# A change to a kernel

A Trainium2 kernel in Tile. Each change is traced through the code before it is run; then its result is given, and at the end why.

## The inputs

From the reference program:

~~~python
D_MODEL = 1024
BATCH = 1
SEQ = 2048
DEPTH = 1
N_META = 16
BLOCK = 128
PAD = BLOCK - N_META
HEAD_DIM = 64
SB_HEADS = 8
SB_WIDTH = SB_HEADS * HEAD_DIM
SWA_Q_HEADS = 16
SWA_KV_HEADS = 2
SWA_GROUP = SWA_Q_HEADS // SWA_KV_HEADS
SWA_WIDTH = SWA_Q_HEADS * HEAD_DIM
SWA_KV_WIDTH = SWA_KV_HEADS * HEAD_DIM
WINDOW = 128
ROPE_THETA = 10000.0
RMS_EPS = 1e-6
SPLITS = (SB_WIDTH, SB_WIDTH, SB_WIDTH, SWA_WIDTH, SWA_KV_WIDTH, SWA_KV_WIDTH, SB_WIDTH, SWA_WIDTH, D_MODEL, D_MODEL)
IN_COLS = sum(SPLITS)
kernel_name = "hybrid_stickbreak_swa_sink_gated"
_drawn_inputs = setup_inputs
def setup_inputs(seed: int = 0) -> dict:
    key = jax.random.key(seed)
    ks = jax.random.split(key, 10)
    f32 = jnp.float32
    x = jax.random.normal(ks[0], (BATCH, SEQ, D_MODEL), f32)
    meta_tokens = jax.random.normal(ks[1], (N_META, D_MODEL), f32)
    norm_gain = 1.0 + 0.02 * jax.random.normal(ks[2], (DEPTH, D_MODEL), f32)
    w_in = jax.random.normal(ks[3], (DEPTH, D_MODEL, IN_COLS), f32) * D_MODEL ** -0.5
    w_branch_sb = jax.random.normal(ks[4], (DEPTH, SB_WIDTH, D_MODEL), f32) * SB_WIDTH ** -0.5
    w_branch_swa = jax.random.normal(ks[5], (DEPTH, SWA_WIDTH, D_MODEL), f32) * SWA_WIDTH ** -0.5
    w_out = jax.random.normal(ks[6], (DEPTH, D_MODEL, D_MODEL), f32) * D_MODEL ** -0.5
    attn_sinks = jax.random.normal(ks[7], (DEPTH, SWA_Q_HEADS), f32)
    final_norm_gain = 1.0 + 0.02 * jax.random.normal(ks[8], (D_MODEL,), f32)
    return {"x": x, "meta_tokens": meta_tokens, "norm_gain": norm_gain, "w_in": w_in,
            "w_branch_sb": w_branch_sb, "w_branch_swa": w_branch_swa, "w_out": w_out,
            "attn_sinks": attn_sinks, "final_norm_gain": final_norm_gain}
def setup_inputs(seed=0):
    import zlib
    import numpy as np
    out = dict(_drawn_inputs(seed))
    spreads = {}
    factors = {'meta_tokens': 4.942, 'norm_gain': 8.0, 'attn_sinks': 8.0, 'final_norm_gain': 3.0}
    for name, (base, spread) in spreads.items():
        noise = np.random.default_rng([zlib.crc32(name.encode()), seed]).standard_normal(out[name].shape)
        drawn = base * np.exp(spread * noise) if base else spread * noise
        out[name] = __import__('jax').numpy.asarray(drawn.astype(out[name].dtype))
    for name, factor in factors.items():
        out[name] = (out[name] * factor).astype(out[name].dtype)
    return out
~~~

## The kernel

This version passes the check below. Parts that the changes do not touch are left out, as marked.

~~~python
from contextlib import ExitStack
import concourse.bass as bass
import concourse.tile as tile
from concourse import mybir
from concourse._compat import with_exitstack
F32 = mybir.dt.float32
F32R = mybir.dt.float32r
I32 = mybir.dt.int32
BF16 = mybir.dt.bfloat16
AF = mybir.ActivationFunctionType
ALU = mybir.AluOpType
AX = mybir.AxisListType
PSUM = bass.MemoryType.PSUM
DRAM = bass.MemoryType.DRAM
P = 128
D = 1024
KT = D // P
SEQ = 2048
NM = 16
GT = 512
RW = GT + NM
NB = SEQ // P
EPS = 1e-6
LT = 5
REST = ((11, 14), (16, 18))
PLAIN = 18
XS = 4
QB = 4
MID = 3
XP = (3, 7)
HS = True
SR = (1.05, 1.09)
ULAG = 3
AB = 6
QW = 6.0
C_SBQ, C_SBK, C_SBV, C_SWQ, C_SWK, C_SWV, C_SBZ, C_SWZ, C_GSB, C_GSW = (
    0, 512, 1024, 1536, 2560, 2688, 2816, 3328, 4352, 5376)
def f32(ap):
    return ap.bitcast(F32)
@with_exitstack
def tile_kernel(ctx, tc, x, xt, meta, metat, gain, w_in, w_sb, w_sw, w_out, sinks, fgain,
                cost, sint, ident_c, sel_c, out):
    nc = tc.nc
    V, A, G, T = nc.vector, nc.scalar, nc.gpsimd, nc.tensor
    def DMA(dst, src):
        nc.sync.dma_start(*(t.bitcast(F32) if t.dtype == F32R else t for t in (dst, src)))
    ctx.enter_context(tc.manual_schedule(engines={mybir.EngineType.PE}))
    cp = ctx.enter_context(tc.tile_pool(name="const", bufs=1, side="left"))
    dp = ctx.enter_context(tc.tile_pool(name="dram", bufs=1, space=DRAM))
    pp = ctx.enter_context(tc.tile_pool(name="ps", bufs=1, space=PSUM))
    def ps(tag):
        return pp.tile([P, 512], F32, tag=tag, name="ps_" + tag, bufs={"g": 2, "z": 2, "zm": 1, "t": 2, "o": 1}[tag])
    A.preload_act_table_set("natural_log_exp_and_others")
    ident = cp.tile([P, P], F32, name="ident")
    gn = cp.tile([P, KT], F32, name="gn")
    sel = cp.tile([P, 2, P], I32, name="sel")
    skb = cp.tile([P, 16], F32, name="skb")
    def late_consts():
        for i in range(2):
            DMA(sel[:, i, :], sel_c)
        DMA(skb, sinks.to_broadcast([P, 16]))
    vm = cp.tile([P, 4, P], F32R, name="vm")
    wm = [cp.tile([P, GT], F32R, name=f"wm{i}") for i in range(2)]
    vn = cp.tile([P, 4], F32, name="vn")
    vf = cp.tile([P, 16], F32, name="vf")
    mx = cp.tile([P, KT, 48], F32R, name="mx")
    mcs = cp.tile([P, 40], F32, name="mcs")
    for t in (vm, mx):
        V.memset(f32(t), 0.0)
    def dram(name, shape, dt=F32):
        return dp.tile(shape, dt, tag=name, name=name)
# ... lines 72 to 84 left out
    def split(h, l, src):
        if hsplit[0]:
            A.copy(h, src)
        else:
            G.tensor_scalar(h, src, 1.0, 1.0, op0=ALU.mult, op1=ALU.mult)
        (V if vsplit[0] else G).tensor_tensor(l, src, f32(h), op=ALU.subtract)
    def evac_split(h, l, acc, scale=1.0):
        A.activation(h, acc, AF.Copy, scale=scale)
        V.scalar_tensor_tensor(l, acc, scale, f32(h), op0=ALU.mult, op1=ALU.subtract)
    def rsqrt(r, ssq, pool, mid=lambda: None, t=None):
        V.tensor_scalar(ssq, ssq, 1.0 / D, EPS, op0=ALU.mult, op1=ALU.add)
        A.activation(r, ssq, AF.Ln)
        A.activation(r, r, AF.Exp, scale=-0.5)
        mid()
        if t is None:
            t = pool.tile([P, 4], F32, tag="nwt", name="nwt", bufs=2)[:r.shape[0], :r.shape[1]]
        V.tensor_tensor(t, r, r, op=ALU.mult)
        V.tensor_tensor(t, t, ssq, op=ALU.mult)
        V.tensor_scalar(t, t, -0.5, 1.5, op0=ALU.mult, op1=ALU.add)
        V.tensor_tensor(r, r, t, op=ALU.mult)
# ... lines 105 to 119 left out
    def chain(*gens):
        for g in gens:
            yield from g
    def drain(*gens):
        for _ in chain(*gens):
            pass
    wp = ctx.enter_context(tc.tile_pool(name="w", bufs=1, side="right"))
    kept = {}
    put_off, ready = [], {}
    def load(c0, w=w_in):
        raw = wp.tile([P, KT, P], F32, tag="raw", name="raw", bufs=2)[:, :w.shape[2], :]
        DMA(raw, w[c0 // P])
        return raw
    def weights(c0, w=w_in, raw=None, split=split):
# ... lines 134 to 136 left out
        wh, wl = (wp.tile([P, KT, P], F32R, tag=t, name=t, bufs=3)[:, :n, :] for t in ("wh", "wl"))
# ... lines 138 to 142 left out
        raw = load(c0, w) if raw is None else raw
# ... lines 144 to 152 left out
    def rings():
        lp = cst.enter_context(tc.tile_pool(name="cl", bufs=1, side="left"))
        return lambda dt=F32R: lp.tile([P, GT], dt, tag="L", name="ringl", bufs=32)
# ... lines 156 to 172 left out
    def finish(ringl, osw, first):
        cp = cst.enter_context(tc.tile_pool(name="wb", bufs=1, side="right"))
        banks = iter(range(1 << 30))
        def bank():
            return ps("gzt"[next(banks) % 3])
        def ringr(n, dt=F32R):
            return cp.tile([P, GT], dt, tag=f"R{n}", name="ringr", bufs=16)
        def small(tag, bufs):
            return cp.tile([P, GT], F32, tag=tag, name=tag, bufs=bufs)
        fg = cp.tile([P, D], F32, name="fg")
        DMA(fg, fgain.to_broadcast([P, D]))
        small("gt", 3), ringr(0), ringr(1)
        cp.tile([P, 48], F32, name="padr")
        def project(acc, ws, ox):
            nk = len(ox)
            for k in range(nk):
                (wh, wl), (h, l) = ws, ox[k]
                T.matmul(acc, lhsT=wh[:, k, :], rhs=h, start=k == 0, stop=False)
                T.matmul(acc, lhsT=wh[:, k, :], rhs=l, start=False, stop=False)
                T.matmul(acc, lhsT=wl[:, k, :], rhs=h, start=False, stop=k == nk - 1)
        for half, groups in enumerate(halves):
            part, merged, wo = {}, {}, {}
            def out_weights(k, ch):
                raw = small("a", AB)
                DMA(raw, w_out[0, k * P:(k + 1) * P, ch * GT:(ch + 1) * GT])
                h, l = wo[k, ch] = ringr(ch), ringr(ch)
                A.copy(h, raw)
                V.tensor_tensor(l, raw, f32(h), op=ALU.subtract)
# ... lines 201 to 228 left out
            for g in groups:
                for ts_ in ((0, 1, 2), (3,)) if g == groups[0] else ((0, 1), (2, 3)):
                    res, ssq = {}, {}
                    end = (half, g, ts_[-1]) == (1, groups[1], 3)
                    for ch in range(2):
                        cs = slice(ch * GT, (ch + 1) * GT)
                        for t in ts_:
                            row = g * GT + t * P
                            if ch == 0:
                                res[t] = cp.tile([P, D], F32, tag="xr", name="res", bufs=3)
# ... lines 239 to 248 left out
                            sq = cp.tile([P, GT], mybir.dt.bfloat16, tag="a", name="sq", bufs=AB)
                            if ch == 0:
                                ssq[t] = cp.tile([P, 2], F32, tag="ssq", name="ssq2", bufs=4)
# ... lines 252 to 255 left out
                            if end and t == 3:
                                V.tensor_tensor(r, r, fg[:, cs], op=ALU.mult)
                                if ch == 0:
                                    s0 = cp.tile([P, 1], F32, tag="rs", name="rs2", bufs=4)
                                    V.tensor_scalar(s0, ssq[t][:, 0:1], 1.0 / D, EPS, op0=ALU.mult, op1=ALU.add)
                    for t in ts_:
                        row = g * GT + t * P
                        if end and t == 3:
                            s1 = ssq[t][:, 1:2]
                            rs, u = (cp.tile([P, 1], F32, tag="rs", name="rs2", bufs=4) for _ in range(2))
# ... lines 266 to 278 left out
                        rs = cp.tile([P, 1], F32, tag="rs", name="rs2", bufs=4)
# ... lines 280 to 289 left out
    xp = fst.enter_context(tc.tile_pool(name="x", bufs=1, side="right"))
    tp = fst.enter_context(tc.tile_pool(name="tmp", bufs=1, side="right"))
    xh, xl = {}, {}
    def tmp(dt=F32, rows=P):
        return tp.tile([rows, GT], dt, tag="tmp", name="tmp", bufs=7)
    def ring_x(dt=F32):
        return tp.tile([P, GT], dt, tag="xs", name="xs", bufs=XS)
    def sums():
        return tp.tile([P, 2, 4], F32, tag="ssq", name="ssq", bufs=3)
    def squares(src, rows, n):
        ssq = sums()
        for i in range(n):
            for f in range(2):
                t = ring_x()
                DMA(t[:rows], src[i * rows:(i + 1) * rows, f * GT:(f + 1) * GT])
                A.activation(t[:rows], t[:rows], AF.Square, accum_out=ssq[:rows, f, i:i + 1])
        return ssq
    def scales(ssq, rows, n, tag="rs", mid=lambda: None):
        V.tensor_tensor(ssq[:rows, 0, :n], ssq[:rows, 0, :n], ssq[:rows, 1, :n], op=ALU.add)
        rs = tp.tile([P, 4], F32, tag=tag, name="rs", bufs=2)
        rsqrt(rs[:rows, :n], ssq[:rows, 0, :n], tp, mid)
        return rs
    def spread(rs, rows, n):
        acc = ps("t")
        for i in range(n):
            T.transpose(acc[:, i * rows:(i + 1) * rows], rs[:rows, i:i + 1].to_broadcast([rows, P]), ident[:rows, :rows])
        return acc[:, :n * rows]
    def scale_rows(rs, rb=None):
        if rb is None:
            rb = tp.tile([P, GT], F32, tag="rb", name="rb", bufs=1)
        A.copy(rb, spread(rs, P, 4))
        return rb
    def x_tiles(key, n):
        xh[key] = xp.tile([P, KT, GT], F32R, tag=f"xh{n}", name="xh")
        xl[key] = xp.tile([P, KT, GT], F32R, tag=f"xl{n}", name="xl")
    def normal(g, k, t, rb):
        V.scalar_tensor_tensor(t, t, gn[:, k:k + 1], rb, op0=ALU.mult, op1=ALU.mult)
        A.copy(xh[g][:, k, :], t)
        yield
        V.tensor_tensor(xl[g][:, k, :], t, f32(xh[g][:, k, :]), op=ALU.subtract)
    def prep(g, rs, rb=None):
        x_tiles(g, g % 2)
        if rb is None:
            rb = scale_rows(rs)
        for k in range(KT):
            t = ring_x()
            DMA(t, xt[g, k])
            drain(normal(g, k, t, rb))
    def prep_meta(rs):
        t = ring_x()[:, :KT * NM].rearrange("p (k t) -> p k t", k=KT)
        DMA(t, metat.rearrange("(k p) t -> p k t", p=P))
        rows = spread(rs, NM, 1)
        V.tensor_tensor(t, t, gn.unsqueeze(2).to_broadcast([P, KT, NM]), op=ALU.mult)
        V.tensor_tensor(t, t, rows.unsqueeze(1).to_broadcast([P, KT, NM]), op=ALU.mult)
        yield
        A.copy(mx[:, :, 0:NM], t)
        V.tensor_tensor(mx[:, :, 32:], t, f32(mx[:, :, 0:NM]), op=ALU.subtract)
    def gemm(acc, w, g, pm=None):
        wh, wl = w
        for k in range(KT):
            T.matmul(acc, lhsT=wh[:, k, :], rhs=xh[g][:, k, :], start=k == 0, stop=False)
            T.matmul(acc, lhsT=wh[:, k, :], rhs=xl[g][:, k, :], start=False, stop=False)
            T.matmul(acc, lhsT=wl[:, k, :], rhs=xh[g][:, k, :], start=False, stop=k == KT - 1)
            if k < KT - 1 or pm is not None:
                yield 0.65
        if pm is not None:
            gemm_meta(pm, w)
    def gemm_meta(pm, w):
        for k in range(KT):
            for t in w:
                T.matmul(pm[:48, :P], lhsT=mx[:, k, :], rhs=t[:, k, :], start=k == 0 and t is w[0],
                         stop=k == KT - 1 and t is w[1])
    def meta_sum(pm):
        t = tp.tile([NM, P], F32, tag="ms", name="ms", bufs=2)
        A.copy(t, pm[32:48, :P])
        V.tensor_tensor(t, pm[0:NM, :P], t, op=ALU.add)
        return t
    def meta_cols(ms, bank="zm"):
        tr = ps(bank)
        T.transpose(tr[:, :NM], ms, ident[:NM, :NM])
        return tr[:, :NM]
    def col_tile(w, g, use, first=False, bank="g", mbank="zm"):
        acc = ps(bank)
        pm = ps(mbank) if first else None
        yield from gemm(acc, w, g, pm)
        use(g, acc, None if pm is None else meta_sum(pm))
        yield 0.65
    spare = [False]
    held_ms = {}
    def load_held():
        for p in range(2):
            held_ms[p] = tp.tile([NM, P], F32, tag="msh", name="msh", bufs=2)
            DMA(held_ms[p], msd[p])
        pending.extend(held)
    def low(acc):
        return acc.bitcast(F32R) if spare[0] else tmp(F32R)
    def sb_k(p):
        def use(g, acc, ms):
            h, l = tmp(F32R), low(acc)
            evac_split(h, l, acc)
            for i, t in enumerate((h, l)):
                DMA(kd[p][g][i][:, :GT], t)
            if ms is not None:
                def later():
                    mc = meta_cols(held_ms[p] if p < 2 else ms, "t" if p < 2 else "zm")
                    h, l = tmp(F32R)[:, :NM], tmp(F32R)[:, :NM]
                    A.copy(h, mc)
                    V.tensor_tensor(l, mc, f32(h), op=ALU.subtract)
                    for i, t in enumerate((h, l)):
                        DMA(kd[p][3][i][:, GT:], t)
                pending.append(later)
        return weights(C_SBK + p * P), use, True
    def sb_q(p):
        def use(g, acc, ms):
            h, l = tmp(F32R), low(acc)
            evac_split(h, l, acc, 0.125)
            DMA(qd[p][g][0], h)
            DMA(qd[p][g][1], l)
        return weights(C_SBQ + p * P), use, False
    def to_rows(acc, hv, lv):
        t = tmp()
        A.copy(t, acc)
        def later():
            tr = ps("zm")
            for i in range(4):
                T.transpose(tr[:, i * P:(i + 1) * P], t[:, i * P:(i + 1) * P], ident)
            evac_split(hv, lv, tr.rearrange("p (b a d) -> p b a d", b=4, a=2))
        return later
    def meta_rows(ms, hv, lv):
        mv = ms.rearrange("p (a d) -> p a d", a=2)
        A.copy(hv, mv)
        V.tensor_tensor(lv, mv, f32(hv), op=ALU.subtract)
    pending, soon, late = [], [], []
    def flush(queue):
        todo = queue[:]
        del queue[:]
        for f in todo:
            f()
    def flush_all():
        while soon or late or pending:
            for queue in (soon, late, pending):
                flush(queue)
    def sb_v(p):
        def use(g, acc, ms):
            t, d = tmp(), tmp()
            A.copy(t, acc)
            V.tensor_tensor(d[:, :GT - 1], t[:, 1:], acc[:, :GT - 1], op=ALU.subtract)
            f0 = p % 2 * 8
            A.copy(vf[:, f0 + g % 2 * 4:f0 + g % 2 * 4 + 4], t.rearrange("p (b q) -> p b q", b=4)[:, :, 0])
            def join(nxt):
                V.tensor_tensor(d[:, GT - 1:], nxt, t[:, GT - 1:], op=ALU.subtract)
                if g % 2 == 0:
                    A.copy(vn[:, p:p + 1], t[:, 0:1])
            def rows():
                tr = ps("zm")
                for i in range(4):
                    T.transpose(tr[:, i * P:(i + 1) * P], d[:, i * P:(i + 1) * P], ident)
                if g < 2:
                    vt = wp.tile([P, 4, 2, P], F32R, tag="raw", name="vt", bufs=2)
                else:
                    vt = tp.tile([P, 4, 2, P], F32R, tag="vt", name="vt", bufs=1)
                evac_split(vt[:, :, :, 0:64], vt[:, :, :, 64:128], tr.rearrange("p (b a d) -> p b a d", b=4, a=2))
                DMA(vd[p][g].rearrange("a p b d -> p b a d"), vt)
            def firsts():
                tr = ps("t")
                T.transpose(tr[:8, :P], vf[:, f0:f0 + 8], ident)
                vb = tmp(F32R)
                for i, t in enumerate((vb[:8, :P], vb[:8, P:2 * P])):
                    if i == 0:
                        A.copy(t, tr[:8, :P])
                    else:
                        V.tensor_tensor(t, tr[:8, :P], f32(vb[:8, :P]), op=ALU.subtract)
                    DMA(vm[96 + 8 * i:104 + 8 * i, p], t)
            def meta():
                mc = meta_cols(ms)
                m = tmp()
                mv, md = m[:, :NM + 1], m[:, 32:64]
                G.memset(m[:, NM:64], 0.0)
                A.copy(mv[:, :NM], mc)
                for a in range(2):
                    r = slice(64 * a, 64 * a + 64)
                    V.tensor_tensor(md[r, NM * a:NM * (a + 1)], mv[r, 1:], mv[r, :NM], op=ALU.subtract)
                join(mv[:, 0:1])
                def turned():
                    tr = ps("t")
                    T.transpose(tr[:32, :P], md, ident)
                    A.copy(vm[0:32, p], tr[:32, :P])
                    V.tensor_tensor(vm[64:96, p], tr[:32, :P], f32(vm[0:32, p]), op=ALU.subtract)
                    A.copy(vm[32:64, p], f32(vm[0:32, p]))
                    rows()
                soon.append(turned)
            if ms is None:
                join(vn[:, p:p + 1] if g % 2 else vf[:, f0 + 4:f0 + 5])
            pending.append(rows if ms is None else meta)
            if g % 2 == 0:
                pending.append(lambda: late.append(firsts))
        return weights(C_SBV + p * P), use, "back"
    def gate(c0, dst, silu):
        def use(g, acc, ms):
            e = tmp()
            A.activation(e, acc, AF.Sigmoid)
            if silu:
                V.tensor_tensor(e, acc, e, op=ALU.mult)
            DMA(dst[g], e)
        return weights(c0), use, False
    def sums_of_x(bp, groups):
        g, g2 = groups
        b = {"11": (g, 0), "12": (g2, 0), "21": (g, KT // 2), "22": (g2, KT // 2)}
        q = {n: [t[i][:, k:k + KT // 2, :] for t in (xh, xl)] for n, (i, k) in b.items()}
        for t in ("s4h", "s4l"):
            bp.tile([P, KT // 2, P], F32R, tag=t, name=t, bufs=2)
        for n in ("t4", "t1", "t3", "t2"):
            q[n] = [bp.tile([P, KT // 2, GT], F32R, tag=n + e, name=n + e) for e in "hl"]
        def whole(n, k):
            t = tmp()
            V.tensor_tensor(t, f32(q[n][0][:, k, :]), f32(q[n][1][:, k, :]), op=ALU.add)
            return t
        def parted(n, k, t):
            h, l = (u[:, k, :] for u in q[n])
            A.copy(h, t)
            V.tensor_tensor(l, t, f32(h), op=ALU.subtract)
        ks = range(KT // 2)
        held = [], []
        for k in ks:
            b11, b12, b22 = (whole(n, k) for n in ("11", "12", "22"))
            t3, t1 = ring_x(), ps(("t", "t", "o", "zm")[k])
            V.tensor_tensor(t3, b22, b12, op=ALU.subtract)
            V.tensor_tensor(b22, t3, b11, op=ALU.add)
            parted("t2", k, b22)
            V.tensor_tensor(t1, b12, b11, op=ALU.subtract)
            held[0].append(t1)
            held[1].append(t3)
        yield q
        for n, ts in zip(("t1", "t3"), held):
            for k in ks:
                parted(n, k, ts[k])
        for k in ks:
            b21, (t2h, t2l) = whole("21", k), (f32(t[:, k, :]) for t in q["t2"])
            V.tensor_tensor(b21, b21, t2h, op=ALU.subtract)
            V.tensor_tensor(b21, b21, t2l, op=ALU.subtract)
            parted("t4", k, b21)
        yield q
    def pair_weights(bp, ca, cb, plain, first):
        t1, t3, t2 = ([wp.tile([P, KT, P], F32R, tag=t, name=t, bufs=3) for t in ("wh", "wl")] for _ in range(3))
        t4 = [bp.tile([P, KT // 2, P], F32R, tag=t, name=t, bufs=2) for t in ("s4h", "s4l")]
        lo, hi = slice(0, KT // 2), slice(KT // 2, KT)
        key = w_in.name, ca, cb
        if key in kept:
            for ts, ks in zip((t1, t3, t2, t4), kept[key]):
                for t, k in zip(ts, ks):
                    DMA(t, k)
        else:
            a, b = load(ca), load(cb)
            s = tp.tile([P, KT, P], F32, tag="vt", name="s", bufs=1)
            def parts(hl, t):
                A.copy(hl[0], t)
                V.tensor_tensor(hl[1], t, f32(hl[0]), op=ALU.subtract)
            parts(t1, a)
            V.tensor_tensor(s[:, hi], a[:, lo], b[:, lo], op=ALU.subtract)
            V.tensor_tensor(s[:, lo], b[:, hi], s[:, hi], op=ALU.subtract)
            parts(t3, s)
            V.tensor_tensor(a[:, lo], a[:, lo], s[:, lo], op=ALU.add)
            V.tensor_tensor(a[:, hi], a[:, hi], s[:, lo], op=ALU.subtract)
            parts(t2, a)
            parts(t4, b[:, hi])
            if plain:
                t5 = [(ring_x if first else tmp)(F32R).rearrange("p (k c) -> p k c", k=KT // 2) for _ in range(2)]
                parts(t5, b[:, lo])
                for c in (ca, cb):
                    kept[w_in.name, c] = [dram(f"{e}_{w_in.name}_{c}", [P, KT, P], F32R) for e in "hl"]
                for k, t in zip(kept[w_in.name, ca], t1):
                    DMA(k, t)
                for k, t, u in zip(kept[w_in.name, cb], t5, t4):
                    DMA(k[:, lo], t)
                    DMA(k[:, hi], u)
            else:
                kept[key] = []
                for n, ts in enumerate((t1, t3, t2, t4)):
                    kept[key].append([dram(f"p{n}{e}_{ca}", list(t.shape), F32R) for e, t in zip("hl", ts)])
                    for k, t in zip(kept[key][n], ts):
                        DMA(k, t)
        w = {"22": t4}
        for (n, n2), t in ((("11", "12"), t1), (("s2", "s3"), t3), (("s1", "s4"), t2)):
            w[n], w[n2] = ([u[:, c] for u in t] for c in (lo, hi))
        return w
    def seven(w, b, tag, use, lead):
        def product(acc, n, m, first, last):
            (wh, wl), (bh, bl) = w[n], b[m]
            for k in range(KT // 2):
                for i, (l, r) in enumerate(((wh, bh), (wh, bl), (wl, bh))):
                    T.matmul(acc, lhsT=l[:, k, :], rhs=r[:, k, :], start=first and k == i == 0,
                             stop=k == KT // 2 - 1 and i == 2, skip_group_check=not (first and last))
        a0, p1 = ps("g"), tmp()
        product(a0, "11", "11", True, lead)
        A.copy(p1, a0)
        if lead:
            a3 = ps(tag)
            product(a3, "12", "21", True, True)
            t = tmp()
            V.tensor_tensor(t, a3, p1, op=ALU.add)
            use(0, 0, t)
        yield
        a1, a2 = ps("z"), ps("t")
        u2, u3 = tmp(), tmp()
        product(a1, "s2", "t2", True, False)
        V.tensor_tensor(u2, a1, p1, op=ALU.add)
        if not lead:
            product(a0, "12", "21", False, True)
            use(0, 0, a0)
        a3 = ps(tag)
        product(a2, "s1", "t1", True, False)
        product(a1, "s3", "t3", False, True)
        V.tensor_tensor(u3, a1, p1, op=ALU.add)
        product(a3, "22", "t4", True, True)
        V.tensor_tensor(p1, a2, u3, op=ALU.add)
        V.tensor_tensor(u3, a3, u3, op=ALU.add)
        use(1, 1, p1)
        use(1, 0, u3)
        yield
        product(a2, "s4", "22", False, True)
        V.tensor_tensor(u2, a2, u2, op=ALU.add)
        use(0, 1, u2)
    def gate_pair(bp, ga, gb, groups, q, tag, plain, lead):
        tiles = ga, gb
        def use(m, n, t):
            c0, dst, silu, src = tiles[m]
            e = tmp()
            A.activation(e, t, AF.Sigmoid)
            if silu:
                V.tensor_tensor(e, t, e, op=ALU.mult)
            o = ring_x()
            DMA(o, src[groups[n]])
            V.tensor_tensor(e, e, o, op=ALU.mult)
            DMA(dst[groups[n]], e)
        w = pair_weights(bp, ga[0], gb[0], plain, lead)
        yield
        yield from seven(w, q, tag, use, lead)
    def in_line(pairs):
        for n, g in enumerate(pairs):
            if n == 0:
                next(g)
                yield n
                next(g)
            next(g)
            if n + 1 < len(pairs):
                next(pairs[n + 1])
                next(pairs[n + 1])
            drain(g)
            yield n
    def tiles_by_tile(makes, groups, meta=False):
        for mk in makes:
            w, use, wants = mk()
            for n, g in enumerate(reversed(groups) if wants == "back" else groups):
                yield from lagged(col_tile(w, g, use, meta and wants and n == 0))
    def by_group(ts, groups):
        for g in groups:
            for w, use, _ in ts:
                yield from lagged(col_tile(w, g, use))
    def lagged(gen):
        for n, c in enumerate(gen):
            yield c
            if n in (2, 4, 6):
                flush({2: soon, 4: late, 6: pending}[n])
    waiting = []
    def then(f):
        if hold[0]:
            waiting.append(f)
        else:
            f()
    hold = [False]
    def window(half, groups, sp):
        kk = sp.tile([P, 4, 9 * P], F32R, name="kk")
        vv = sp.tile([P, 9, 2, P], F32R, name="vv")
        ct = sp.tile([P, 2 * GT], F32, name="ct")
        sn = sp.tile([P, 2 * GT], F32, name="sn")
        DMA(ct, cost[:, groups[0] * GT:(groups[0] + 2) * GT])
        DMA(sn, sint[:, groups[0] * GT:(groups[0] + 2) * GT])
        sp.tile([P, 2, GT], F32R, tag="q", name="q", bufs=QB)
        for t in ("ph", "pl", "ch", "cl"):
            sp.tile([P, 4, P], F32R, tag=t, name=t, bufs=1)
        sp.tile([P, 2, GT], F32, tag="os", name="os", bufs=1)
        if half == 0:
            cm, sm = mcs[:, 0:NM], mcs[:, NM:2 * NM]
            DMA(cm, cost[:, SEQ:])
# ... lines 674 to 679 left out
        def rope(acc, c, s, t, u, scale):
            for o in range(0, P, 64):
                A.activation(u[o:o + 32], acc[o + 32:o + 64], AF.Copy, scale=scale)
                A.activation(u[o + 32:o + 64], acc[o:o + 32], AF.Copy, scale=scale)
            V.scalar_tensor_tensor(t, acc, scale, c, op0=ALU.mult, op1=ALU.mult)
            V.tensor_tensor(u, u, s, op=ALU.mult)
            V.tensor_tensor(t, t, u, op=ALU.add)
        def put_k(t, c0, n):
            cs = slice(c0, c0 + n)
            for a in range(2):
                r = slice(64 * a, 64 * a + 64)
                o = slice(64 - 64 * a, 128 - 64 * a)
                for d in (r, o):
                    A.copy(kk[d, 2 * a, cs], t[r])
                for d in (r, o):
                    V.tensor_tensor(kk[d, 2 * a + 1, cs], t[r], f32(kk[r, 2 * a, cs]), op=ALU.subtract)
        def cols(n):
            return slice(n * GT, (n + 1) * GT)
        def sw_k():
            def use(g, acc, ms):
                n = g - groups[0]
                t = tmp()
                rope(acc, ct[:, cols(n)], sn[:, cols(n)], t, tmp(), 1.0)
                then(lambda: put_k(t, n * GT, GT))
                if ms is not None:
                    def later():
                        t, u = (tmp()[:, :NM] for _ in range(2))
                        rope(meta_cols(ms, "t"), cm, sm, t, u, 1.0)
                        put_k(t, 8 * P, NM)
                    pending.append(later)
            return weights(C_SWK), use, True
        def sw_v():
            def use(g, acc, ms):
                n = g - groups[0]
                rows = to_rows(acc, vv[:, 4 * n:4 * n + 4, :, 0:64], vv[:, 4 * n:4 * n + 4, :, 64:128])
                def later():
                    rows()
                    if ms is not None:
                        meta_rows(ms, vv[:NM, 8, :, 0:64], vv[:NM, 8, :, 64:128])
                    if half == 0 and n == 0:
                        DMA(ksv, kk[:, :, 0:P])
                        DMA(vsv, vv[:, 0].rearrange("p a d -> p (a d)"))
                pending.append(later)
            return weights(C_SWV), use, True
        qs = {}
        def sw_q(p):
            def use(g, acc, ms):
                n = g - groups[0]
                t = tmp()
                rope(acc, ct[:, cols(n)], sn[:, cols(n)], t, tmp(), 0.125)
                q = sp.tile([P, 2, GT], F32R, tag="q", name="q", bufs=QB)
                def put_q():
                    for a in range(2):
                        r = slice(64 * a, 64 * a + 64)
                        o = slice(64 - 64 * a, 128 - 64 * a)
                        A.copy(q[r, a, :], t[r])
                        V.tensor_tensor(q[o, a, :], t[r], f32(q[r, a, :]), op=ALU.subtract)
                then(put_q)
                qs[p, g] = q, clock[0] + QW
            return weights(C_SWQ + p * P), use, False
        def scores(s, g, i, st):
            kv = s // 2
            blk = 4 * (g - groups[0]) + i
            sc = sp.tile([P, 4, P + 1], F32, tag="sc", name="sc", bufs=4)
# ... lines 744 to 758 left out
            nm, den = (sp.tile([P, 4], F32, tag=t, name=t, bufs=2) for t in ("nm", "den"))
# ... lines 760 to 766 left out
        def differences(b):
            w = tmp().rearrange("p (b a d) -> p b a d", b=2, a=2)
            V.tensor_tensor(w, f32(vv[:, b:b + 2]), f32(vv[:, b + 1:b + 3]), op=ALU.subtract)
            t = tmp()[:, :2 * P].rearrange("p (b a d) -> p b a d", b=2, a=2)
            V.tensor_tensor(t, w[:, :, :, 0:64], w[:, :, :, 64:], op=ALU.add)
            d = ring_x(F32R).rearrange("p (b a d) -> p b a d", b=2, a=2)
            A.copy(d[:, :, :, 0:64], t)
            V.tensor_tensor(d[:, :, :, 64:], t, f32(d[:, :, :, 0:64]), op=ALU.subtract)
            dv.extend([d[:, 0], d[:, 1]])
        def turn(s, g, i, st):
            tr = ps("t")
            for hh in range(4):
                T.transpose(tr[:, hh * P:(hh + 1) * P], st["sc"][:, hh, :P], ident)
            ph, pl, ch, cl = (sp.tile([P, 4, P], F32R, tag=t, name=t, bufs=1) for t in ("ph", "pl", "ch", "cl"))
            evac_split(ph, pl, tr.rearrange("p (a k) -> p a k", a=4))
            for full, cur in ((ph, ch), (pl, cl)):
                G.affine_select(out=cur, in_=f32(full), pattern=[[0, 4], [-1, P]],
                                compare_op=ALU.is_ge, fill=0.0, base=0, channel_multiplier=1)
            st["p"] = (ph, pl, ch, cl)
        def values(s, g, i, st):
            kv = s // 2
            blk = 4 * (g - groups[0]) + i
            if i == 0:
                os_[0] = sp.tile([P, 2, GT], F32, tag="os", name="os", bufs=1)
# ... lines 791 to 807 left out
        def attend():
            units = [(s, g, i, {}) for s in range(4) for g in groups for i in range(4)]
            n = len(units)
            for u in range(n + ULAG):
                if u >= ULAG:
                    turn(*units[u - ULAG])
                yield 1.25
                if u < n:
                    last = 2 * units[u][0] + 1, units[u][1]
                    while last not in qs or (clock[0] < qs[last][1] and not ending):
                        yield 0
                    scores(*units[u])
                    if u < 4:
                        differences(2 * u)
                    yield 0.9
                if u >= ULAG:
                    values(*units[u - ULAG])
        return sw_k, sw_v, sw_q, attend, ending
    def stick(groups, bp, squared=()):
        kt, vc = {}, {}
        rows_of = {}
        mask, xq = [], []
        bp.tile([P, 4, P], F32R, tag="v", name="vc", bufs=5)
        for t, name, n in (("q1", "q1", 2), ("q2", "q2", 2), ("wh", "wth", 3), ("wl", "wtl", 3)):
            bp.tile([P, GT], F32R, tag=t, name=name, bufs=n)
# ... lines 833 to 839 left out
        def load_kv(h, g):
            p, a = divmod(h, 2)
            r = slice(64 * a, 64 * a + 64)
            if h not in kt:
                if h == 1:
                    bp.tile([P, 40], F32, name="pad")
                kt[h] = bp.tile([P, (4 - groups[0]) * GT + NM], F32R, tag=f"k{h % 2}", name="kt", bufs=1)
            for c in range(g, 4):
                if (h, c) in vc:
                    continue
                c0 = (c - groups[0]) * GT
                cs = slice(c0, c0 + GT + (NM if c == 3 else 0))
                DMA(kt[h][0:64, cs], kd[p][c][0][r])
                DMA(kt[h][64:128, cs], kd[p][c][1][r])
                v = vc[h, c] = bp.tile([P, 4, P], F32R, tag="v", name="vc", bufs=5)
                DMA(v, vd[p][c][a])
        def load_q(h, g):
            p, a = divmod(h, 2)
            r = slice(64 * a, 64 * a + 64)
            q1 = bp.tile([P, GT], F32R, tag="q1", name="q1", bufs=2)
            q2 = bp.tile([P, GT], F32R, tag="q2", name="q2", bufs=2)
            for t in range(2):
                DMA(q1[64 * t:64 * t + 64], qd[p][g][t][r])
                DMA(q2[64 * t:64 * t + 64], qd[p][g][1 - t][r])
            return q1, q2
        state = {}
        pairs = {}
        def pair(h, g):
            if (h // 2, g) not in pairs:
                pairs[h // 2, g] = ring_x()[:, :P].rearrange("p (j a m) -> p j a m", j=4, a=2), ring_x()
            return pairs[h // 2, g]
        def row(h, g, n, j):
            if n == j == 0:
                load_kv(h, g)
                state[h, g] = {"q": load_q(h, g), "last": {}}
                n1 = len(state) - 1
                for t, acc in xq:
                    A.activation(t, t, AF.Square, accum_out=acc)
                del xq[:]
                if n1 > 5:
                    for src, acc in squared[2 * n1 - 12:2 * n1 - 10]:
                        t = bp.tile([P, GT], F32, tag="xq", name="xq", bufs=4)
                        DMA(t, src)
                        xq.append((t, acc))
            st = state[h, g]
            last = st["last"]
            b0 = 4 * (g + n) + j
            nb = min(4, NB - b0)
            end = b0 + nb == NB
            w = nb * P + (NM if end and nb < 4 else 0)
            k0 = (b0 - 4 * groups[0]) * P
            own = end and nb == 4
            z = ps("z")
            zm = ps("zm") if own else None
            parts = [(z, 0, w // 2), (zm, w // 2, w + NM)] if own else [(z, 0, w)]
            w = parts[-1][2]
            for t, qt in enumerate(st["q"]):
                lq = qt[:, j * P:(j + 1) * P]
                for acc, a, b in parts:
                    T.matmul(acc[:, :b - a], lhsT=lq, rhs=kt[h][:, k0 + a:k0 + b], start=t == 0, stop=t == 1)
            r = bp.tile([P, RW], F32, tag="row", name="row", bufs=12)
            for acc, a, b in parts:
                A.activation(r[:, a:b], acc[:, :b - a], AF.Sigmoid, scale=-1.0)
            if not mask:
                mask.append(bp.tile([P, RW], BF16, name="mask"))
                G.memset(mask[0], 0.0)
                G.affine_select(out=mask[0][:, :P], in_=mask[0][:, :P], pattern=[[1, P]], compare_op=ALU.is_ge,
                                fill=1.0, base=-1, channel_multiplier=-1)
            if n == 0:
                V.tensor_tensor_scan(r[:, :w], r[:, :w], mask[0][:, :w], 1.0, op0=ALU.mult, op1=ALU.max)
            else:
                V.tensor_tensor_scan(r[:, :w], r[:, :w], r[:, :w], last[j], op0=ALU.mult, op1=ALU.min)
            last[j] = r[:, w - 1:w]
            rows_of[h, g, n, j] = r
            if end:
                G.tensor_copy(pair(h, g)[0][:, j, h % 2], r[:, w - NM:w])
        def turn(h, g, n, i):
            i = 3 - i if n == 0 else i
            nr = i + 1 if n == 0 else 4
            tr = ps("t")
            for j in range(nr):
                k0 = (i - j) % 4 * P
                T.transpose(tr[:, j * P:(j + 1) * P], rows_of[h, g, n - (j > i), j][:, k0:k0 + P], ident)
            m = nr * P
            wh = bp.tile([P, GT], F32R, tag="wh", name="wth", bufs=3)
            wl = bp.tile([P, GT], F32R, tag="wl", name="wtl", bufs=3)
            evac_split(wh[:, :m], wl[:, :m], tr[:, :m])
            av_todo.append((h, g, vc[h, g + n][:, i, :], wh[:, :m], wl[:, :m], n == 0 and i == 3, i == (0 if g == 3 else 3) and g + n == 3))
        def turn_meta(h, g):
            tr = ps("t")
            for j in range(4):
                T.transpose(tr[:32, j * P:(j + 1) * P], pair(h, g)[0][:, j].rearrange("p a m -> p (a m)"), ident)
            w = wm[g % 2]
            evac_split(w[0:32], w[32:64], tr[:32])
            A.copy(w[64:96], f32(w[0:32]))
            av_todo.append((h, g, vm[:, h // 2, :], w, None, False, False))
        def values():
            h, g, v, wh, wl, first, last = av_todo.pop(0)
            st = state[h, g]
            if first:
                st["o"] = ps("o")
            o = st["o"]
# ... lines 942 to 948 left out
            for r in (wh, wl):
                T.matmul(o[:, :n], lhsT=v, rhs=r, start=first and r is wh, stop=last and r is wl)
            if last:
                p, a = divmod(h, 2)
                t, both = tmp(), pair(h, g)[1]
# ... lines 954 to 959 left out
        steps = [(h, g, n, j) for h in range(8) for g in reversed(groups) for n in range(4 - g) for j in range(4)]
        n = len(steps)
        turned = []
        for s in range(n + LT + 3):
            if s < n:
                row(*steps[s])
                yield 0.45 if s > LT else 1.0
            t = s - LT
            if 0 <= t < n:
# ... lines 969 to 980 left out
    plain = ([(C_GSB + p * P, gs[p], False, None) for p in range(8)] + [(C_GSW + p * P, gw[p], False, None) for p in range(8)])
# ... lines 982 to 987 left out
    hand.enter_context(tc.manual_schedule(engines={mybir.EngineType.DVE}))
    with (tc.tile_pool(name="start", bufs=1, side="left") as bp,
# ... lines 990 to 992 left out
        def unscaled(g, k, t):
            DMA(t, xt[g, k])
            uh, ul = xh["u", g][:, k, :], xl["u", g][:, k, :]
            A.activation(uh, t, AF.Copy, scale=gn[:, k:k + 1])
            V.scalar_tensor_tensor(ul, t, gn[:, k:k + 1], f32(uh), op0=ALU.mult, op1=ALU.subtract)
        def wide(g, i):
            t = bp.tile([P, D], F32, tag="row0", name="row0", bufs=3)
            DMA(t, x[g * GT + i * P:g * GT + (i + 1) * P, :])
            return t
        def square(t, ssq, i, f=0):
            A.activation(t, t, AF.Square, accum_out=ssq[:, f, i:i + 1])
        def products(g, n, tag):
            accs[g, n] = ps(tag)
            drain(gemm(accs[g, n], ts[n][0], ("u", g)))
        def meta_product(n):
            pm = ps("zm")
            gemm_meta(pm, ts[n][0])
            ms[n] = meta_sum(pm)
        def scaled(g, n, rb):
            t = tmp()
            V.tensor_tensor(t, accs[g, n], rb, op=ALU.mult)
            return t
        def in_turns(*gens):
            live = list(gens)
            while live:
                live = [i for i in live if next(i, i) is not i]
# ... lines 1019 to 1022 left out
        def by_halves(wh, wl, raw):
            a, b = slice(0, KT // 2), slice(KT // 2, KT)
            A.copy(wh[:, a], raw[:, a])
            V.tensor_tensor(wl[:, a], raw[:, a], f32(wh[:, a]), op=ALU.subtract)
            def rest():
                A.copy(wh[:, b], raw[:, b])
                G.tensor_tensor(wl[:, b], raw[:, b], f32(wh[:, b]), op=ALU.subtract)
            second.append(rest)
        raw = load(C_SBK)
# ... lines 1032 to 1035 left out
        for k in range(KT):
            raws.append(bp.tile([P, GT], F32, tag="raw0", name="raw0", bufs=KT))
# ... lines 1038 to 1048 left out
        def blocks(g):
            r = slice(g * GT + 3 * P, (g + 1) * GT)
            ts = [(wide(g, i), i, 0) for i in range(3)] + [(ring_x(), 3, f) for f in range(2)]
            for t, i, f in ts[3:]:
                DMA(t, x[r, f * GT:(f + 1) * GT])
            return ts
# ... lines 1055 to 1059 left out
        xh["u", g1] = bp.tile([P, KT, GT], F32R, tag="uh", name="uh")
        xl["u", g1] = bp.tile([P, KT, GT], F32R, tag="ul", name="ul")
        for k in range(KT):
            unscaled(g1, k, bp.tile([P, GT], F32, tag="raw1", name="raw1", bufs=4) if k < 4 else tmp())
        rb0 = scale_rows(rs, bp.tile([P, GT], F32, tag="rb0", name="rb0"))
# ... lines 1065 to 1074 left out
        def last_weights(n):
            c = (C_SWK, C_SWV)[n]
            ready[c] = weights(c, raw=raw2[n])
# ... lines 1078 to 1099 left out
        raw = load(C_SWQ)
        pair = wp.tile([P, KT, P], F32, tag="raw", name="raw", bufs=2).rearrange("p k c -> p (k c)")
# ... lines 1102 to 1124 left out
    put_off = None
    held = pending[:]
    del pending[:]
    for half, groups in enumerate(halves):
        gts = gts_of[half]
        with tc.tile_pool(name=f"swa{half}", bufs=1, side="left") as sp:
            m = half == 0
            vsplit[0] = True
            if not m:
                ts = [mk() for mk in sbt[:3]]
                rs = rs1
            if not m:
                prep(groups[1], rs)
                A.activation(tp.tile([P, 4], F32, tag="nwt", name="nwt", bufs=2)[:, :1], xl[groups[1]][:, 0, 0:1], AF.Exp, scale=0.0)
                drain(by_group(ts, groups[:1]), by_group(ts, groups[1:]))
            if m:
                late_consts()
            sw_k, sw_v, sw_q, attend, ending = window(half, groups, sp)
            q = [[lambda p=p: sw_q(p) for p in (2 * s, 2 * s + 1)] for s in range(4)]
            steps = [(s, g) for s in range(4) for g in groups]
            if m:
# ... lines 1146 to 1158 left out
                late.extend(meta_k)
                pending.append(load_held)
            else:
                drain(tiles_by_tile([sw_k, sw_v], groups), tiles_by_tile(q[0], groups[:1]))
# ... lines 1163 to 1165 left out
            side = attend()
            weave(main, side, 4 * 2.15 / 20.8 * SR[half])
            ending.append(1)
            drain(side)
            flush_all()
        with tc.tile_pool(name=f"sb{half}", bufs=1, side="left") as bp:
            hsplit[0] = vsplit[0] = True
            next_sums = {g: sums() for g in halves[1]} if half == 0 else {}
            side = stick(groups, bp, [(x[g * GT + i * P:g * GT + (i + 1) * P, f * GT:(f + 1) * GT], ssq[:, f, i:i + 1])
                                      for g, ssq in next_sums.items() for i in range(4) for f in range(2)])
            ahead = 3 - half
            drain(tiles_by_tile(gts[1:ahead], groups))
            rest, pairs0 = REST[half]
            cost_sb = 8 * sum(4 * (4 - g) for g in groups) * 1.31 + 8 * 0.75
            ratio = cost_sb / ((rest - ahead) * 10.4)
            weave(tiles_by_tile(gts[ahead:rest], groups), side, ratio)
            drain(side)
        with tc.tile_pool(name=f"pairs{half}", bufs=1, side="left") as bp:
            ts = [mk() for mk in gts[rest:pairs0]]
            sums_q = sums_of_x(bp, groups)
            tq = next(sums_q)
            for n, (w, use, _) in enumerate(ts):
                for i, g in enumerate(groups):
                    drain(lagged(col_tile(w, g, use, bank="gz"[i])))
            order = gss[half]
            todo = in_line([gate_pair(bp, order[n], order[n + 1], groups, tq, ("o", "zm")[n // 2 % 2],
                                      half == 0 and n < PLAIN, n == pairs0) for n in range(pairs0, 26, 2)])
            next(todo)
            next(sums_q)
            for n in todo:
                if half == 0 and n == 4:
# ... lines 1197 to 1199 left out
                    rs = tp.tile([P, 8], F32, tag="rs8", name="rs", bufs=1)
                    rsqrt(rs, t, tp, t=u)
                    rs0, rs1 = rs[:, :4], rs[:, 4:]
        if half == 0:
            rb = scale_rows(rs0)
            ts = [mk() for mk in gts[26:]]
# ... lines 1206 to 1208 left out
        else:
# ... lines 1210 to 1212 left out
            for mk in gts[26:]:
                if mk is gts[-1]:
                    with tc.manual_schedule(engines={mybir.EngineType.Activation}):
                        drain(tiles_by_tile([mk], groups))
                        A.preload_act_table_set("natural_log_exp_and_others")
# ... lines 1218 to 1221 left out
            osw.update(gated(zw, None, todo, ringl, tmp))
    first = weights(0, w_sw)
    fst.close()
    finish(ringl, osw, first)
    cst.close()
_OUT = (2048, 1024)
def kernel(**inputs):
    import numpy as np
    import concourse.bacc as bacc
    from concourse.bass_utils import run_bass_kernel_spmd
    a = {k: np.asarray(v) for k, v in inputs.items()}
    half = 32
    inv = np.power(10000.0, (-np.arange(half, dtype=np.float32) / np.float32(half)).astype(np.float64)).astype(np.float32)
    pos = np.arange(SEQ + NM - 1, -1, -1, dtype=np.float32)
    ang = (pos[None, :] * inv[:, None]).astype(np.float64)
    sin = np.sin(ang).astype(np.float32)
    q = np.arange(P)
    def col_tiles(w):
        return w.reshape(w.shape[0] // P, P, w.shape[1] // P, P).transpose(2, 1, 0, 3)
    arrays = {
# ... lines 1242 to 1252 left out
        "cost": np.tile(np.cos(ang).astype(np.float32), (4, 1)),
        "sint": np.tile(np.concatenate([-sin, sin]), (2, 1)),
# ... lines 1255 to 1259 left out
    args = [nc.dram_tensor(f"in_{k}", v.shape, mybir.dt.from_np(v.dtype), kind="ExternalInput").ap()
            for k, v in arrays.items()]
    args.append(nc.dram_tensor("out_0", _OUT, F32, kind="ExternalOutput").ap())
# ... lines 1263 to 1267 left out
~~~

## The check

Each version is built for the chip and then run in the instruction-level simulator with its race detector on. The run must end, and the outputs must be finite and agree with the reference within bounds. A version can fail by a data race, a semaphore race, a deadlock, NaN or inf, wrong values, a read of memory that it has not written, or a refusal by the build. The simulator fills memory that was never written with NaN and refuses most reads of bytes that still belong to an earlier tile. Tile gives a tile its slot at its first write; tiles of one tag take their slots in the order in which the code first writes them, while other ready work may be reordered; a deadlock over slots is found when the kernel is built.

## Change 1, to the kernel above

~~~diff
--- before.py
+++ after.py
@@ -527,7 +527,10 @@
             b21, (t2h, t2l) = whole("21", k), (f32(t[:, k, :]) for t in q["t2"])
             V.tensor_tensor(b21, b21, t2h, op=ALU.subtract)
             V.tensor_tensor(b21, b21, t2l, op=ALU.subtract)
-            parted("t4", k, b21)
+            held[0].append(b21)
+        yield q
+        for k, t in zip(ks, held[0][KT // 2:]):
+            parted("t4", k, t)
         yield q
     def pair_weights(bp, ca, cb, plain, first):
         t1, t3, t2 = ([wp.tile([P, KT, P], F32R, tag=t, name=t, bufs=3) for t in ("wh", "wl")] for _ in range(3))
@@ -572,7 +575,7 @@
         for (n, n2), t in ((("11", "12"), t1), (("s2", "s3"), t3), (("s1", "s4"), t2)):
             w[n], w[n2] = ([u[:, c] for u in t] for c in (lo, hi))
         return w
-    def seven(w, b, tag, use, lead):
+    def seven(w, b, tag, use, lead, between):
         def product(acc, n, m, first, last):
             (wh, wl), (bh, bl) = w[n], b[m]
             for k in range(KT // 2):
@@ -587,13 +590,16 @@
             product(a3, "12", "21", True, True)
             t = tmp()
             V.tensor_tensor(t, a3, p1, op=ALU.add)
-            use(0, 0, t)
         yield
         a1, a2 = ps("z"), ps("t")
         u2, u3 = tmp(), tmp()
         product(a1, "s2", "t2", True, False)
         V.tensor_tensor(u2, a1, p1, op=ALU.add)
-        if not lead:
+        if lead:
+            between()
+            use(0, 0, t)
+            yield
+        else:
             product(a0, "12", "21", False, True)
             use(0, 0, a0)
         a3 = ps(tag)
@@ -609,7 +615,7 @@
         product(a2, "s4", "22", False, True)
         V.tensor_tensor(u2, a2, u2, op=ALU.add)
         use(0, 1, u2)
-    def gate_pair(bp, ga, gb, groups, q, tag, plain, lead):
+    def gate_pair(bp, ga, gb, groups, q, tag, plain, lead, between):
         tiles = ga, gb
         def use(m, n, t):
             c0, dst, silu, src = tiles[m]
@@ -623,16 +629,22 @@
             DMA(dst[groups[n]], e)
         w = pair_weights(bp, ga[0], gb[0], plain, lead)
         yield
-        yield from seven(w, q, tag, use, lead)
+        yield from seven(w, q, tag, use, lead, between)
     def in_line(pairs):
         for n, g in enumerate(pairs):
             if n == 0:
                 next(g)
                 yield n
+                with tc.manual_schedule(engines={mybir.EngineType.DVE}):
+                    next(g)
+                    next(g)
+                    next(pairs[1])
+                    next(g)
+            else:
                 next(g)
-            next(g)
+                if n + 1 < len(pairs):
+                    next(pairs[n + 1])
             if n + 1 < len(pairs):
-                next(pairs[n + 1])
                 next(pairs[n + 1])
             drain(g)
             yield n
@@ -868,17 +880,19 @@
             if (h // 2, g) not in pairs:
                 pairs[h // 2, g] = ring_x()[:, :P].rearrange("p (j a m) -> p j a m", j=4, a=2), ring_x()
             return pairs[h // 2, g]
+        def row_tile():
+            return bp.tile([P, RW], F32, tag="row", name="row", bufs=15 if squared else 12)
         def row(h, g, n, j):
             if n == j == 0:
+                state[h, g] = {"q": load_q(h, g), "last": {}}
                 load_kv(h, g)
-                state[h, g] = {"q": load_q(h, g), "last": {}}
                 n1 = len(state) - 1
                 for t, acc in xq:
                     A.activation(t, t, AF.Square, accum_out=acc)
                 del xq[:]
                 if n1 > 5:
                     for src, acc in squared[2 * n1 - 12:2 * n1 - 10]:
-                        t = bp.tile([P, GT], F32, tag="xq", name="xq", bufs=4)
+                        t = row_tile()[:, :GT]
                         DMA(t, src)
                         xq.append((t, acc))
             st = state[h, g]
@@ -897,7 +911,7 @@
                 lq = qt[:, j * P:(j + 1) * P]
                 for acc, a, b in parts:
                     T.matmul(acc[:, :b - a], lhsT=lq, rhs=kt[h][:, k0 + a:k0 + b], start=t == 0, stop=t == 1)
-            r = bp.tile([P, RW], F32, tag="row", name="row", bufs=12)
+            r = row_tile()
             for acc, a, b in parts:
                 A.activation(r[:, a:b], acc[:, :b - a], AF.Sigmoid, scale=-1.0)
             if not mask:
@@ -1189,7 +1203,7 @@
                     drain(lagged(col_tile(w, g, use, bank="gz"[i])))
             order = gss[half]
             todo = in_line([gate_pair(bp, order[n], order[n + 1], groups, tq, ("o", "zm")[n // 2 % 2],
-                                      half == 0 and n < PLAIN, n == pairs0) for n in range(pairs0, 26, 2)])
+                                      half == 0 and n < PLAIN, n == pairs0, lambda: next(sums_q)) for n in range(pairs0, 26, 2)])
             next(todo)
             next(sums_q)
             for n in todo:
~~~

### Trace

1. The hunks, in order.
 - `sums_of_x`: `b21` (tag `tmp`, bufs 7) is appended to `held[0]`; a new `yield q` comes before the `parted("t4", ...)` loop, giving three yields.
 - `seven`: gains `between`. With `lead`, `use(0, 0, t)` moves from before the first yield to after `u2`, behind `between()`, and a yield is added.
 - `gate_pair`: passes `between` on.
 - `in_line`: for n == 0, three steps of pair 0 and the first step of pair 1 run under `manual_schedule` of DVE. Tags concerned: `wh`, `wl`, `raw`, `vt`, `s4h`, `s4l`, `tmp`, `xs`; banks g, z, t, zm.
 - `row`: `load_q` goes before `load_kv`; tag `xq` disappears and its tiles take tag `row`, with 15 or 12 slots.
 - Caller: passes `lambda: next(sums_q)`.

2. Do the generators stay in step? `tq = next(sums_q)` reaches yield 1. `next(todo)` runs `pair_weights` of pair 0. The second `next(sums_q)` splits t1 and t3 and computes the four `b21`. `between()` makes the third call, which splits t4 and meets the last `yield q`. Only the lead pair calls it, once per half, so no StopIteration arises. Closed by the three yields.

3. Is the right slice split? `held[0]` holds four t1 entries, then four b21, so `held[0][KT // 2:]` is indices 4..7 with KT = 8. The loop `zip(("t1", "t3"), held)` indexes `ts[k]` for k 0..3 before any b21 is appended. The values are right. The read of t4 in `product(a3, "22", "t4", ...)` comes after `between()` in code order.

4. Do seven `tmp` slots suffice in the lead pair? First writes in order: b21 four times, p1, t, u2, making seven. `u3` is named early but is first written in `V.tensor_tensor(u3, a1, p1, ...)`. The next first write is `e` in `use(0, 0, t)`, behind the t4 splits that release b21. The count fits exactly.

5. Which instructions does the new DVE block put in order? The lead generator's steps:
 - step A, to yield 1: products "11" and "12", then V writes `t`.
 - step B, to the new yield: product s2, V writes `u2`, t4 splits, `use(0, 0, t)`.
 - `next(pairs[1])`: all of `pair_weights` for pair 1.
 - step C: products s1, s3, "22", then V writes `u3`, then `V.tensor_tensor(p1, a2, u3, op=ALU.add)`, and so on.
 After the block: step A of pair 1, then `drain(g)`, which holds `product(a2, "s4", "22", False, True)`.
 So pair 1's weight subtractions precede step C's adds on DVE, in manual order. PE is in manual order for the whole kernel.

6. What does pair 1's `pair_weights` need? `t1, t3, t2` each take one `wh` and one `wl`, both with `bufs=3`. Pair 0's t1, t3, t2 occupy all three slots of each tag, so pair 1's three need all three released.
 In half 0, does it compute or load? The key is the triple `(w_in.name, ca, cb)`. The plain branch stores only pairs `(w_in.name, c)`; triples are stored only by earlier non-plain pairs. Pair 0 is n = 14 < 18, so plain, and the half-0 pairs start here. Pair 1 (n = 16) therefore takes the `else` branch, which contains `V.tensor_tensor(hl[1], t, f32(hl[0]), op=ALU.subtract)` on DVE.

7. First slot: pair 0's t1 is read by "11" and "12", both in step A. It is free by then, so `parts(t1, a)` goes through.
 Second slot: t3 is read by s2 (step B) and s3 (step C). Can PE reach s3 without a DVE add of step C? PE issues s1 into `a2` (bank t, released by the earlier t1 splits), then s3 into `a1`, whose earlier reader is `u2` in step B. Neither needs step C's DVE work. So `parts(t3, s)` waits for PE and then proceeds; this one closes.

8. Third slot: pair 0's t2 serves s1 and s4, as `(("s1", "s4"), t2)` says. `parts(t2, a)` of pair 1 starts with `A.copy(hl[0], t)` into a `wh` tile, and its subtraction writes a `wl` tile. Both wait until s4 of pair 0 has read t2.
 What does s4 need? It accumulates into `a2` with first False, while `V.tensor_tensor(p1, a2, u3, op=ALU.add)` must still read `a2` holding s1 alone. Tile tracks this write-after-read, so s4 waits for that add.
 Where is that add on DVE? In step C, behind pair 1's `parts(t2, a)` subtraction, by the manual order of the block.
 The cycle: DVE's subtraction for pair 1's t2 waits for a slot that s4 frees; s4 waits for DVE's p1 add; the p1 add stands behind the subtraction in DVE's order.

9. Could something break the cycle? A free slot elsewhere: bufs is 3 for both tags, and pair 1's t1 and t3 already hold the two released ones; they stay live until pair 1's products, whose last come after s4 on PE. A different engine for the subtraction: `parts` names `V`. Reordering on DVE: that is what the manual block takes away; both instructions lie inside the `with`. In the version before, `next(pairs[n + 1])` came after the step with the p1 add, and no DVE block surrounded it there. Nothing in the printed lines breaks it.

10. Half 1: its pairs may find their triple in `kept`, where `DMA(t, k)` uses no DVE for the weights; the contents of `gss` are left out. This does not matter to half 0.

11. The `row` hunk: 15 × 528 × 4 = 31680 bytes replaces 12 × 2112 + 4 × 2048 = 33536, so space shrinks. Two squared tiles are live at a time, each read by the Square at the next head and then dropped, leaving thirteen slots for rows against twelve before. The squared slice `[:, :GT]` is written whole by its DMA before being read. Without `squared` (half 1) the pool keeps 12 and allocates no xq.

12. `load_q` before `load_kv`: distinct tags q1, q2 against k0, k1, v; `n1` still counts after the state entry. The order alone opens no unwritten read.

13. Weighing: value flow, step counts and space hold. The slot cycle of step 8 is fixed by the in-order DVE block, the in-order PE and three slots, so it occurs on every schedule and is met when the kernel is built. The forecast is a deadlock over the `wh`/`wl` slots.

Verdict before the run: it deadlocks (chance of passing: 6 in 100).

### Result

The version deadlocked.

~~~text
DeadlockException: Deadlock detected!
Tile raw_7770 (needed by I-7771, InstDMACopy from kernel.py::46) is waiting for a slot of tag 'raw' (without tag= or offset=, a tile's tag is its name) of pool 'w' (bufs=2); all of that tag's slots are held by raw_7551, raw_7553.
Tile xs_7751 (needed by I-7752, InstDMACopy from kernel.py::46) is waiting for a slot of tag 'xs' (without tag= or offset=, a tile's tag is its name) of pool 'tmp' (bufs=4); all of that tag's slots are held by xs_7625, xs_7632, xs_7668, xs_7704.
Tile wh_7547 (needed by I-7564, InstTensorCopy from kernel.py::548) is waiting for a slot of tag 'wh' (without tag= or offset=, a tile's tag is its name) of pool 'w' (bufs=3); all of that tag's slots are held by wh_7412, wh_7543, wh_7545.
If the tiles on a line above must be live at the same time, raise bufs= for their tag or give some of them another tag.
  line 1277, in kernel: with tile.TileContext(nc, schedule_with_timeline_sim=True) as tc:
~~~

## Trying a fix

Step 8 found this fault. wh_7547, needed by the copy I-7564, is pair 1's t2; its three holders are pair 0's t2 (wh_7412) and pair 1's t1 and t3 (wh_7543, wh_7545). The raw_7770 and xs_7751 waits are downstream. Step C must precede `next(pairs[1])` in the DVE order.

~~~diff
--- before.py
+++ after.py
@@ -639,6 +639,6 @@
                     next(g)
                     next(g)
+                    next(g)
                     next(pairs[1])
-                    next(g)
             else:
                 next(g)
~~~

The p1 add now stands before pair 1's weight subtractions, so s4 needs only that add and pair 1's "11", whose t1 split also comes earlier. Then s4 frees the third slot. The new order writes the `e` tiles before pair 1's t5 tiles; with the b21 tiles released, seven `tmp` slots suffice. The rest of the change, never yet simulated, is the larger risk. Chance of passing: 81 in 100.

The patched version passed the check.

The patched version passed, so the cycle is gone; it was not run on a chip. The patch cures the fault and keeps the DVE block. It gives up only the place of pair 1's splits before step C. One correction: "s4 needs only that add and pair 1's "11"" leaves out s1, s3 and "22", which PE issues before s4.

## Why change 1 failed

The deciding rule comes from the code: three slots per tag, a last reader `s4` that must follow the read of `a2` on DVE, and a manual DVE order that puts pair 1's t2 subtraction, which writes the `wl` slot and reads the copy in the `wh` slot, before that read. The cycle closes on every schedule. In the kernel at the top, `next(pairs[n + 1])` came after the step with the add, so this cycle could not arise, whether or not DVE's order was fixed there. The printed `in_line` opens no DVE block; the lines that close the earlier `hand` block are left out, so step 9's remark that no DVE block surrounded it rests on them.

On a chip. The build stops while the instructions are being ordered, so no program exists and nothing reaches a chip.

The trace in hindsight. The forecast was right. Step 8 decided it, with step 6 supplying the three slots and step 7 clearing the first two. Two slips do not touch it: step 5 lists product "22" before the write of `u3`, which the code places between s3 and "22", and step 11 says the Square runs at the next head, where `if n == j == 0` makes it the next pair of head and group. The result bears out step 9: nothing else breaks the cycle. The message names `wh` and not `wl`; step 8's wait for the `wl` tile stands behind the copy into the `wh` tile. The patched version passed with the late t4 split, the `between` call, the shared `row` tag and the `load_q` order in place, which agrees with steps 2 to 4, 11 and 12 without testing each hunk alone. Step 10 rested on the left-out `gss` and was not needed.

To carry over. When a manual engine order moves the next unit's preparation ahead of the current unit's remaining work, count the slots of each tag it takes, and check whether the last reader of the tile to be released waits on an instruction now placed behind that preparation.
